# Keeping the last eight expert blocks' gelu outputs in SBUF between the PEER up and down passes, with the down pass taking blocks in rotated order

A Trainium2 kernel in raw Bass, reviewed for correctness before it was run.

## The reference

~~~python
import math
import jax, jax.numpy as jnp
from jax import lax
import numpy as np
D_MODEL = 1024
BATCH = 1
SEQ = 512
DEPTH = 1
DEC_BATCH = 1
DEC_SEQ = 256
PAST_LEN = 128
MIX_W = D_MODEL
ATT_W = MIX_W // 2
ATT_HEADS = 4
ATT_V_DIM = ATT_W // ATT_HEADS
ATT_QK_DIM = ATT_V_DIM // 2
ROT_DIM = ATT_QK_DIM // 4
ROPE_THETA = 500000.0
Q_BLOCK = 128
M_W = MIX_W - ATT_W
M_HEADS = 4
M_HEAD_DIM = M_W // M_HEADS
M_CHUNK = 128
CONV_K = 5
N_GATES = 4 * M_HEADS
SPLITS = (ATT_W, ATT_W, ATT_W, M_W, M_W, M_W, M_W, N_GATES)
PROJ_W = sum(SPLITS)
SPLIT_AT = tuple(sum(SPLITS[:j + 1]) for j in range(len(SPLITS) - 1))
PEER_HEADS = 8
PEER_QDIM = 256
PEER_HALF = PEER_QDIM // 2
N_KEYS = 128
N_EXPERTS = N_KEYS * N_KEYS
PEER_TOPK = 16
PEER_BLOCK = 128
PLE_DIM = 256
EPS = 1e-6
kernel_name = "hymba_diffattn_mlstm_peer_encoder"
def rms_norm(x, w):
    x32 = x.astype(jnp.float32)
    y = x32 * lax.rsqrt(jnp.mean(x32 * x32, axis=-1, keepdims=True) + EPS)
    return (y * w.astype(jnp.float32)).astype(x.dtype)
def rope_tables(seq):
    inv = ROPE_THETA ** (-jnp.arange(0, ROT_DIM, 2, dtype=jnp.float32) / ROT_DIM)
    ang = jnp.arange(seq, dtype=jnp.float32)[:, None] * inv[None, :]
    return jnp.cos(ang), jnp.sin(ang)
def apply_partial_rope(x, cos, sin):
    half = ROT_DIM // 2
    xf = x.astype(jnp.float32)
    c = cos[:, None, None, :]
    s = sin[:, None, None, :]
    x1 = xf[..., :half]
    x2 = xf[..., half:ROT_DIM]
    out = jnp.concatenate([x1 * c - x2 * s, x2 * c + x1 * s, xf[..., ROT_DIM:]], axis=-1)
    return out.astype(x.dtype)
def diff_attention(q, k, v, lam):
    b, s = q.shape[:2]
    nb = s // Q_BLOCK
    qb = jnp.moveaxis(q.reshape(b, nb, Q_BLOCK, ATT_HEADS, 2, ATT_QK_DIM), 1, 0)
    def block(qi):
        sc = jnp.einsum('bqhcd,bkhcd->bhcqk', qi, k).astype(jnp.float32)
        p = jax.nn.softmax(sc, axis=-1)
        a = p[:, :, 0] - lam * p[:, :, 1]
        return jnp.einsum('bhqk,bkhe->bqhe', a.astype(v.dtype), v)
    out = lax.map(block, qb)
    return jnp.moveaxis(out, 0, 1).reshape(b, s, ATT_HEADS, ATT_V_DIM)
def centered_conv(x, w):
    c = x.shape[-1]
    return lax.conv_general_dilated(
        x, w[:, None, :].astype(x.dtype), window_strides=(1,),
        padding=[(CONV_K // 2, CONV_K // 2)],
        dimension_numbers=('NWC', 'WIO', 'NWC'), feature_group_count=c)
def mlstm_scan(q, k, v, ig, fg):
    b, h, s, d = q.shape
    nc = s // M_CHUNK
    def chunks(t):
        return jnp.moveaxis(t.reshape(b, h, nc, M_CHUNK, *t.shape[3:]), 2, 0)
    logf = jax.nn.log_sigmoid(fg)
    lower = jnp.tril(jnp.ones((M_CHUNK, M_CHUNK), dtype=bool))
    def step(carry, xs):
        C, n, m = carry
        qc, kc, vc, ic, lfc = xs
        bcum = jnp.cumsum(lfc, axis=-1)
        dlog = jnp.where(lower, bcum[..., :, None] - bcum[..., None, :] + ic[..., None, :], -jnp.inf)
        inter = bcum + m[..., None]
        m_t = jnp.maximum(inter, jnp.max(dlog, axis=-1))
        w = jnp.exp(dlog - m_t[..., None])
        sc = jnp.exp(inter - m_t)
        wqk = w * jnp.einsum('bhtd,bhsd->bhts', qc, kc)
        num = sc[..., None] * jnp.einsum('bhtd,bhde->bhte', qc, C) + jnp.einsum('bhts,bhse->bhte', wqk, vc)
        den = sc * jnp.einsum('bhtd,bhd->bht', qc, n) + jnp.sum(wqk, axis=-1)
        h_out = num / jnp.maximum(jnp.abs(den), jnp.exp(-m_t))[..., None]
        b_last = bcum[..., -1]
        rel = b_last[..., None] - bcum + ic
        m_new = jnp.maximum(b_last + m, jnp.max(rel, axis=-1))
        dec = jnp.exp(rel - m_new[..., None])
        keep = jnp.exp(b_last + m - m_new)
        C_new = keep[..., None, None] * C + jnp.einsum('bhs,bhsd,bhse->bhde', dec, kc, vc)
        n_new = keep[..., None] * n + jnp.einsum('bhs,bhsd->bhd', dec, kc)
        return (C_new, n_new, m_new), h_out
    init = (jnp.zeros((b, h, d, d), jnp.float32), jnp.zeros((b, h, d), jnp.float32),
            jnp.zeros((b, h), jnp.float32))
    _, hs = lax.scan(step, init, (chunks(q), chunks(k), chunks(v), chunks(ig), chunks(logf)))
    return jnp.moveaxis(hs, 0, 2).reshape(b, h, s, d)
def mlstm_mixer(mq, mk, mv, mo, gates, conv_w, gain):
    b, s, _ = mq.shape
    qk = jax.nn.silu(centered_conv(jnp.concatenate([mq, mk], axis=-1), conv_w))
    mq, mk = jnp.split(qk, 2, axis=-1)
    def heads(t):
        return t.reshape(b, s, M_HEADS, M_HEAD_DIM).transpose(0, 2, 1, 3).astype(jnp.float32)
    q = heads(mq)
    k = heads(mk) * (M_HEAD_DIM ** -0.5)
    v = heads(mv)
    g = gates.astype(jnp.float32).transpose(0, 2, 1).reshape(b, 4, M_HEADS, s)
    i_f, f_f, i_b, f_b = g[:, 0], g[:, 1], g[:, 2], g[:, 3]
    h_fwd = mlstm_scan(q, k, v, i_f, f_f)
    flip = lambda t: jnp.flip(t, axis=2)
    h_bwd = flip(mlstm_scan(flip(q), flip(k), flip(v), flip(i_b), flip(f_b)))
    hsum = (h_fwd + h_bwd).transpose(0, 2, 1, 3)
    o = jax.nn.sigmoid(mo.astype(jnp.float32)).reshape(b, s, M_HEADS, M_HEAD_DIM)
    hn = rms_norm(o * hsum, gain.reshape(M_HEADS, M_HEAD_DIM))
    return hn.reshape(b, s, M_W).astype(mq.dtype)
def peer(xn, wq, subkeys, u, v):
    b, s, d = xn.shape
    t = b * s
    xf = xn.reshape(t, d)
    q = (xf @ wq).reshape(t, PEER_HEADS, 2, PEER_HALF)
    s1 = jnp.einsum('thd,hkd->thk', q[:, :, 0], subkeys[:, 0]).astype(jnp.float32)
    s2 = jnp.einsum('thd,hkd->thk', q[:, :, 1], subkeys[:, 1]).astype(jnp.float32)
    v1, i1 = lax.top_k(s1, PEER_TOPK)
    v2, i2 = lax.top_k(s2, PEER_TOPK)
    cand = (v1[..., :, None] + v2[..., None, :]).reshape(t, PEER_HEADS, PEER_TOPK * PEER_TOPK)
    sc, ci = lax.top_k(cand, PEER_TOPK)
    e1 = jnp.take_along_axis(i1, ci // PEER_TOPK, axis=-1)
    e2 = jnp.take_along_axis(i2, ci % PEER_TOPK, axis=-1)
    nblk = t // PEER_BLOCK
    idx = (e1 * N_KEYS + e2).reshape(nblk, PEER_BLOCK, PEER_HEADS * PEER_TOPK)
    g = jax.nn.softmax(sc, axis=-1).reshape(nblk, PEER_BLOCK, PEER_HEADS * PEER_TOPK)
    def block(args):
        xb, ib, gb = args
        a = jnp.einsum('td,tkd->tk', xb, u[ib]).astype(jnp.float32)
        act = (jax.nn.gelu(a, approximate=False) * gb).astype(xb.dtype)
        return jnp.einsum('tk,tkd->td', act, v[ib])
    out = lax.map(block, (xf.reshape(nblk, PEER_BLOCK, d), idx, g))
    return out.reshape(b, s, d)
def encoder_trunk(x, p, norm_mix, w_in, gate_bias, conv_qk, lambda_qk, attn_gain, mlstm_gain,
                  w_out, norm_ffn, peer_wq, peer_subkeys, peer_u, peer_v, norm_ple,
                  ple_w_gate, ple_w_proj, norm_final):
    b, s, _ = x.shape
    cos, sin = rope_tables(s)
    for li in range(DEPTH):
        lam_init = 0.8 - 0.6 * math.exp(-0.3 * li)
        lq = lambda_qk[li].astype(jnp.float32)
        lam = jnp.exp(jnp.sum(lq[0] * lq[1])) - jnp.exp(jnp.sum(lq[2] * lq[3])) + lam_init
        h = rms_norm(x, norm_mix[li])
        proj = h @ w_in[li]
        aq, ak, av, mq, mk, mv, mo, gt = jnp.split(proj, SPLIT_AT, axis=-1)
        aq = apply_partial_rope(aq.reshape(b, s, ATT_HEADS, 2, ATT_QK_DIM), cos, sin) * (ATT_QK_DIM ** -0.5)
        ak = apply_partial_rope(ak.reshape(b, s, ATT_HEADS, 2, ATT_QK_DIM), cos, sin)
        av = av.reshape(b, s, ATT_HEADS, ATT_V_DIM)
        att = diff_attention(aq, ak, av, lam)
        att = (rms_norm(att, attn_gain[li]) * (1.0 - lam_init)).reshape(b, s, ATT_W)
        mem = mlstm_mixer(mq, mk, mv, mo, gt + gate_bias[li], conv_qk[li], mlstm_gain[li])
        x = x + jnp.concatenate([att.astype(x.dtype), mem.astype(x.dtype)], axis=-1) @ w_out[li]
        x = x + peer(rms_norm(x, norm_ffn[li]), peer_wq[li], peer_subkeys[li], peer_u[li], peer_v[li])
        gate = jax.nn.sigmoid((rms_norm(x, norm_ple[li]) @ ple_w_gate[li]).astype(jnp.float32))
        x = x + ((p[li] @ ple_w_proj[li]).astype(jnp.float32) * gate).astype(x.dtype)
    return rms_norm(x, norm_final)
def setup_inputs(seed: int = 0) -> dict:
    key = jax.random.key(seed)
    ks = jax.random.split(key, 24)
    f32 = jnp.float32
    nrm = lambda k, shape, scale: jax.random.normal(k, shape, f32) * scale
    gain = lambda k, shape: 1.0 + 0.02 * jax.random.normal(k, shape, f32)
    f_bias = jnp.linspace(3.0, 6.0, M_HEADS, dtype=f32)
    zb = jnp.zeros((M_HEADS,), f32)
    gate_off = jnp.stack([zb, f_bias, zb, f_bias])
    gate_bias = (0.1 * jax.random.normal(ks[6], (DEPTH, 4, M_HEADS), f32) + gate_off).reshape(DEPTH, N_GATES)
    return {
        "x_prompt": nrm(ks[0], (BATCH, SEQ, D_MODEL), 1.0),
        "x_sample": nrm(ks[1], (DEC_BATCH, DEC_SEQ, D_MODEL), 1.0),
        "p_prompt": nrm(ks[2], (DEPTH, BATCH, SEQ, PLE_DIM), 1.0),
        "p_sample": nrm(ks[3], (DEPTH, DEC_BATCH, DEC_SEQ, PLE_DIM), 1.0),
        "norm_mix": gain(ks[4], (DEPTH, D_MODEL)),
        "w_in": nrm(ks[5], (DEPTH, D_MODEL, PROJ_W), D_MODEL ** -0.5),
        "gate_bias": gate_bias,
        "conv_qk": nrm(ks[7], (DEPTH, CONV_K, 2 * M_W), CONV_K ** -0.5),
        "lambda_qk": nrm(ks[8], (DEPTH, 4, ATT_QK_DIM), 0.1),
        "attn_gain": gain(ks[9], (DEPTH, ATT_V_DIM)),
        "mlstm_gain": gain(ks[10], (DEPTH, M_W)),
        "w_out": nrm(ks[11], (DEPTH, MIX_W, D_MODEL), MIX_W ** -0.5),
        "norm_ffn": gain(ks[12], (DEPTH, D_MODEL)),
        "peer_wq": nrm(ks[13], (DEPTH, D_MODEL, PEER_HEADS * PEER_QDIM), D_MODEL ** -0.5),
        "peer_subkeys": nrm(ks[14], (DEPTH, PEER_HEADS, 2, N_KEYS, PEER_HALF), PEER_HALF ** -0.5),
        "peer_u": nrm(ks[15], (DEPTH, N_EXPERTS, D_MODEL), D_MODEL ** -0.5),
        "peer_v": nrm(ks[16], (DEPTH, N_EXPERTS, D_MODEL), PEER_HEADS ** -0.5),
        "norm_ple": gain(ks[17], (DEPTH, D_MODEL)),
        "ple_w_gate": nrm(ks[18], (DEPTH, D_MODEL, D_MODEL), D_MODEL ** -0.5),
        "ple_w_proj": nrm(ks[19], (DEPTH, PLE_DIM, D_MODEL), PLE_DIM ** -0.5),
        "norm_final": gain(ks[20], (D_MODEL,)),
    }
def reference(x_prompt, x_sample, p_prompt, p_sample, norm_mix, w_in, gate_bias, conv_qk,
              lambda_qk, attn_gain, mlstm_gain, w_out, norm_ffn, peer_wq, peer_subkeys,
              peer_u, peer_v, norm_ple, ple_w_gate, ple_w_proj, norm_final):
    weights = (norm_mix, w_in, gate_bias, conv_qk, lambda_qk, attn_gain, mlstm_gain, w_out,
               norm_ffn, peer_wq, peer_subkeys, peer_u, peer_v, norm_ple, ple_w_gate,
               ple_w_proj, norm_final)
    y_prompt = encoder_trunk(x_prompt, p_prompt, *weights)
    y_sample = encoder_trunk(x_sample, p_sample, *weights)
    return (y_prompt, y_sample)
_drawn_inputs = setup_inputs
def setup_inputs(seed=0):
    import zlib
    import numpy as np
    out = dict(_drawn_inputs(seed))
    spreads = {}
    factors = {'attn_gain': 9.719,
     'mlstm_gain': 8.529,
     'norm_ffn': 9.068,
     'norm_ple': 64.0,
     'norm_final': 8.674}
    for name, (base, spread) in spreads.items():
        noise = np.random.default_rng([zlib.crc32(name.encode()), seed]).standard_normal(out[name].shape)
        drawn = base * np.exp(spread * noise) if base else spread * noise
        out[name] = __import__('jax').numpy.asarray(drawn.astype(out[name].dtype))
    for name, factor in factors.items():
        out[name] = (out[name] * factor).astype(out[name].dtype)
    return out
~~~

## The kernel before

This version passed the check below.

Parts that the change does not touch are left out, as marked.

~~~python
from contextlib import ExitStack
import concourse.bass as bass
from concourse import mybir
ALU = mybir.AluOpType
ACT = mybir.ActivationFunctionType
AX = mybir.AxisListType
F32 = mybir.dt.float32
U32 = mybir.dt.uint32
BF16 = mybir.dt.bfloat16
P = 128
D = 1024
DC = D // P
NT = 6
TOK = NT * P
H = 4
HALF = 8
QK = 64
PH = 8
K16 = 16
NSLOT = PH * K16
NCAND = 4 * K16 + (K16 - 4) * 4
EPS = 1e-6
LAM_INIT = 0.2
NEG = -3.0e38
NK = 128
NGATE = 16
FIRST_TILE = {"B": 4, "A": 0}
TILES = {"B": 2, "A": 4}
ORDER = ("B", "A")
SEQS = [(0, 4), (4, 2)]
ND = 4
DTOK = ND * P
TU = 8
PART = 32
UNITS = ND * P // TU
PARTS = DTOK // PART
GRP = 4
NGRP = NK // GRP
NS = 2
URING = 3
BLOCKS = [("mq", 1536), ("mk", 2048), ("mv", 2560), ("mo", 3072), ("aq", 0), ("ak", 512), ("av", 1024)]
GATE0 = 3584
NIN = len(BLOCKS)
PER_SEQ = NIN + 2 + 4
CHOICE_STEPS = 2 * PH + 1 + PH + 4 + 1
NORMS = ("mixB", "mixA", "ffnB", "ffnA", "pleA", "pleB", "finA", "finB")
NORM_TILES = {"mixB": 2, "mixA": 4, "ffnB": 2, "ffnA": 4, "pleA": 4, "pleB": 2, "finA": 4, "finB": 2}
ONCE = {"conv_done": 8, "silu_done": 8, "ps_done": 16, "pq_copied": 16, "nm_done": 8, "mem_squared": 8, "rope_done": 4,
        "gates_done": 2, "gates_copied": 2, "gate_abs": 1, "gate_exp": 1, "gate_ln": 1, "rows_done": 1,
        "cols_trans": 1, "cols_done": 2, "cvar": 2, "crstd": 2, "pads_made": 3}
def norms_before(k, event):
    earlier = NORMS[:NORMS.index(k)]
    tiles = sum(NORM_TILES[e] for e in earlier)
    return {"ssq": tiles, "var": tiles, "rstd": tiles, "hn": tiles, "trans": 2 * tiles, "hT": 2 * tiles}[event]
def mix0(s):
    return 2 * H + 2 * TILES[s]
def proj_end(s, i):
    return (4, 8)[i] if i < 2 else 2 * H + (i - 1) * TILES[s]
def mlstm_slots(s):
    nt = TILES[s]
    steps = [("bc", 0, 0)] + [("weights", 0, j) for j in range(nt)]
    for h in range(H):
        if h + 1 < H:
            steps.append(("bc", h + 1, 0))
        steps += [("out", h, t) for t in range(nt)]
        if h + 1 < H:
            steps += [("weights", h + 1, j) for j in range(nt)]
    n = 3 * nt
    return [steps[len(steps) * i // n:len(steps) * (i + 1) // n] for i in range(n)]
def choice_steps(i):
    return ([("keys", i, q) for q in range(2 * PH)] + [("cand", i, 0)] + [("best", i, h) for h in range(PH)]
            + [("look", i, k) for k in range(4)] + [("shift", i, 0)])
SECOND = choice_steps(1)
SEARCH_FIRST = choice_steps(0) + SECOND[:2 * PH] + [("scale", 0, 0)] + SECOND[2 * PH:]
DOTS = [("dot", r // P, r % P) for r in range(NS * NSLOT)]
# ... lines 76 to 106 left out
FIRST = 14
TILE_SLOTS = 27
# ... lines 109 to 137 left out
MIX_PLAN, LEFT = plan_mixing()
EARLY = dots_at(MIX_PLAN, [("slot", i) for i in range(3 * TILES["A"])])
LATER = [("cat", 0)] + [("out", g) for g in range(2 * TILES["A"])]
WIDE = EARLY + dots_at(MIX_PLAN, LATER + [("wq", q) for q in range(12)])
PLACES = row_places(EARLY, WIDE)
UP_PLAN, LEFT = plan_up(LEFT)
TAIL_SHARE = (5, 5, 5, 5, 5, 4, 2, 0)
TAIL_ROWS = sum(TAIL_SHARE)
LAST_ROWS = LEFT[len(LEFT) - TAIL_ROWS:]
TAIL_PLAN = [take(LAST_ROWS, n) for n in TAIL_SHARE]
LEFT = LEFT[:len(LEFT) - TAIL_ROWS]
DOWN_PLAN = [LEFT[len(LEFT) * n // (NK - 2):len(LEFT) * (n + 1) // (NK - 2)] for n in range(NK - 2)] + [[], []]
def hymba_layer(nc, x_a, x_b, pT_a, pT_b, norm_mix, w_in, gate_w, gate_b, conv_w, lambda_qk, attn_gain,
# ... lines 151 to 153 left out
    with ctx:
        def sb(name, shape, dt=F32):
            return ctx.enter_context(nc.sbuf_tensor(name, shape, dt))
        def sem(name):
            return ctx.enter_context(nc.semaphore(name))
        WORDS = 48176
# ... lines 160 to 178 left out
        X_AT, HT_AT, W_AT = 0, NT * D, NT * D + 4096
        PRE_AT = W_AT + 8192
        MT_AT = PRE_AT + 2 * H * 516
        VM_AT = MT_AT + 4096
        MO_AT = VM_AT + 4 * H * (P + 1)
        AV_AT = MO_AT + 2048
        WS_AT = AV_AT + 2048
        WBC_AT = WS_AT + 4096
        SEL_AT = WBC_AT + 1024
        NOW_AT = SEL_AT + 1024
        CAND_AT = NOW_AT + 2048
        XN_AT = CAND_AT + 2048
        ROW_AT = XN_AT + 2048
        assert ROW_AT + URING * D <= WORDS
        X = view(X_AT, NT, D)
        W = view(W_AT, 2, DC, 512)
# ... lines 195 to 235 left out
        UB_AT = VM_AT
# ... lines 237 to 241 left out
        gst = [view(W_AT + i * NK * PART, NK, PART) for i in range(2)]
        gst_a = view(WS_AT + 2048, 2, DTOK)
        gf = [view(HT_AT + i * GRP * DTOK, PARTS, GRP * PART) for i in range(2)]
        vbf = [arena[:, at:at + GRP * D].bitcast(BF16).rearrange("p (a k n) -> p a k n", a=2, k=GRP)
# ... lines 246 to 264 left out
        def tiny(*dims, dt=F32):
# ... lines 266 to 273 left out
            if len(dims) == 2:
                v = v.rearrange("p (a b) -> p a b", a=dims[0])
            elif len(dims) == 3:
                v = v.rearrange("p (a b c) -> p a b c", a=dims[0], b=dims[1])
            return v
# ... lines 279 to 285 left out
        ropet = tiny(4, 2, HALF)
        ssq = tiny(NT)
        var = tiny(NT)
        rstd = tiny(NT)
        lsum = tiny(2)
        lexp = tiny(2)
        nlam = tiny(1)
        acol = tiny(NT, 36)
        floor = tiny(NT, 36)
        den = tiny(2)
        rden = tiny(2)
        hsum = tiny(2, P)
        mss = tiny(NT * H)
        ass_ = tiny(NT * H)
        mrs = tiny(NT * H)
        ars = tiny(NT * H)
        nmax = tiny(2, 2)
        z = tiny(2, 2)
        rz = tiny(2)
        nl = tiny(1)
        PK = 3304
        pk = sb("pk", [P, PK])
        kp = [0]
        def peer_tiny(*dims, dt=F32):
# ... lines 310 to 317 left out
            if len(dims) == 2:
                v = v.rearrange("p (a b) -> p a b", a=dims[0])
            elif len(dims) == 3:
                v = v.rearrange("p (a b c) -> p a b c", a=dims[0], b=dims[1])
            return v
# ... lines 323 to 344 left out
        ps = ctx.enter_context(nc.psum_tensor("ps", [P, 8, 512], F32))
        x_ready = [sem(f"x_ready{t}") for t in range(NT)]
        w_ready = [sem(f"w_ready{i}") for i in range(2)]
        lam_ready, consts_ready, wbc_ready = sem("lam_ready"), sem("consts_ready"), sem("wbc_ready")
        mk, sel_made = sem("mk"), sem("sel_made")
        gw_ready = sem("gw_ready")
        N = {e: sem(f"norm_{e}") for e in ("ssq", "var", "rstd", "hn", "trans", "hT")}
        MIXER = ("gates_done", "gates_copied", "proj_done", "proj_copied", "rope_done", "qk_trans", "qk_copied",
# ... lines 353 to 358 left out
        Q = {s: {n: once[n] if n in ONCE else sem(f"{n}_{s}") for n in MIXER} for s in ORDER}
# ... lines 360 to 363 left out
        now_ready, chosen = sem("now_ready"), sem("chosen")
        best_ready, gate_e, gate_ready = sem("best_ready"), sem("gate_e"), sem("gate_ready")
        idx_ready = sem("idx_ready")
        row_ready = [sem(f"row_ready{i}") for i in range(6)]
# ... lines 368 to 370 left out
        u_ready = [sem(f"u_ready{i}") for i in range(4)]
        uh_done, u_split, up_done, gelu_done = sem("uh_done"), sem("u_split"), sem("up_done"), sem("gelu_done")
        ga_out = [sem("ga_out0"), sem("ga_out1")]
        tab_trans, tab_done = sem("tab_trans"), sem("tab_done")
        oh_step, oh_ready = sem("oh_step"), sem("oh_ready")
        g_mm, g_evac = sem("g_mm"), sem("g_evac")
        g_out = [sem("g_out0"), sem("g_out1")]
        v_ready = [sem(f"v_ready{i}") for i in range(4)]
        a_ready = [sem(f"a_ready{i}") for i in range(4)]
        gates_in = [sem("gates_in0"), sem("gates_in1")]
        vh_done, vl_done = sem("vh_done"), sem("vl_done")
        weighed, ah_done, act_done, dn_done = sem("weighed"), sem("ah_done"), sem("act_done"), sem("dn_done")
        x_done = sem("x_done")
        ple_ready = sem("ple_ready")
# ... lines 385 to 394 left out
        scr_s = nc.dram_tensor("scr_scores", (NT, P, 2 * PH, P), F32, kind="Internal").ap()
        scr_a = nc.dram_tensor("scr_gelu", (NK, P, DTOK), F32, kind="Internal").ap()
        scr_g = nc.dram_tensor("scr_gates", (PARTS, P, NK, PART), F32, kind="Internal").ap()
        v_blocks = peer_v.rearrange("(a b) d -> a b d", b=NK)
        def w_source(n):
            if n >= 2 * PER_SEQ:
# ... lines 401 to 419 left out
        SLOTS = {s: mlstm_slots(s) for s in ORDER}
        TOPK_TILE = (4, 5, 0, 1, 2, 3)
        @block.sync
        def _(sp):
# ... lines 424 to 438 left out
            sp.dma_start(convw, conv_w).then_inc(consts_ready, 16)
            sp.dma_start(again, attn_gain).then_inc(consts_ready, 16)
            sp.dma_start(mgain, mlstm_gain).then_inc(consts_ready, 16)
            sp.dma_start(ropet, rope.rearrange("(t p) a b -> p t a b", p=P)).then_inc(consts_ready, 16)
            sp.wait_ge(N["hn"], norms_before("mixA", "hn") + 4)
            sp.dma_start(lq, lambda_qk.rearrange("(o a) b -> o a b", o=1).to_broadcast([P, 4, QK])).then_inc(lam_ready, 16)
            for s in ORDER:
                nt = TILES[s]
                first = w_index(s, 0)
                for n in range(max(first, 2), first + NIN + 2):
                    load_block(n)
                if s == "A":
                    sp.wait_ge(Q[s]["bc_done"], H)
                    for t in range(4):
                        if t == 3:
                            sp.wait_ge(Q[s]["qk_trans"], 2 * nt)
                        load_x(t)
                sp.wait_ge(Q[s]["att_done"], nt * H)
                sp.wait_ge(Q[s]["cat_done"], 2 * nt)
                sp.dma_start(wbc, row_of(norm_ffn)).then_inc(wbc_ready, 16)
                if s == "A":
                    sp.wait_ge(Q[s]["out_done"], 2 * nt)
                sp.dma_start(subk[s], subkeysT).then_inc(subk_ready, 16)
                for n in range(first + NIN + 2, first + PER_SEQ):
                    load_block(n)
            for n in range(NK):
                if n >= 4:
                    sp.wait_ge(u_split, n - 3)
                sp.dma_start(uf[:, n % 4], uT[n]).then_inc(u_ready[n % 4], 16)
            def load_v(h):
                if h >= 4:
                    sp.wait_ge(vl_done, 2 * (h - 3))
                k = 2 * (h % 2)
                sp.dma_start(vf[h // 2 % 2][:, k:k + 2], v_blocks[:, 2 * h:2 * h + 2, :]).then_inc(v_ready[h % 4], 16)
            def load_a(h):
                if h >= 4:
                    sp.wait_ge(act_done, 2 * (h - 3))
                k = 2 * (h % 2)
                sp.dma_start(af[h // 2 % 2][:, k:k + 2], scr_a[2 * h:2 * h + 2].rearrange("k p n -> p k n")).then_inc(a_ready[h % 4], 16)
            def load_gates(g):
                if g >= 2:
                    sp.wait_ge(weighed, GRP * (g - 1))
                sp.dma_start(gf[g % 2], scr_g[:, :, g * GRP:(g + 1) * GRP].rearrange("s p k n -> p s (k n)")).then_inc(gates_in[g % 2], 16)
            sp.wait_ge(Q["A"]["ps_copied"], 2 * PH)
            for i in range(2):
                sp.wait_ge(score_out["A"][i], 16 * PH)
            load_v(0)
            load_v(1)
            sp.wait_ge(best_ready, NT)
            for i in range(2):
                sp.wait_ge(ga_out[i], 16 * GRP)
            for h in range(4):
                load_a(h)
            for i in range(2):
                sp.wait_ge(g_out[i], 16 * PARTS // 2)
            sp.wait_ge(g_mm, UNITS)
            load_gates(0)
            load_gates(1)
            sp.wait_ge(u_split, NK)
            load_v(2)
            load_v(3)
            for n in (2 * PER_SEQ, 2 * PER_SEQ + 1):
                load_block(n)
            for i in range(2):
                sp.wait_ge(ga_out[i], 16 * NK // 2)
            for g in range(2, NGRP):
                load_v(2 * g)
                load_a(2 * g)
                load_gates(g)
                load_v(2 * g + 1)
                load_a(2 * g + 1)
            sp.dma_start(wbc2, row_of(norm_ple)).then_inc(wbc_ready, 16)
            sp.wait_ge(act_done, NK)
            sp.dma_start(pT[:, :, 0:512], pT_a.rearrange("(c p) n -> p c n", p=P)).then_inc(ple_ready, 16)
            sp.dma_start(wp, ple_w_proj.rearrange("(c p) n -> p c n", p=P)).then_inc(ple_ready, 16)
            sp.dma_start(pT[:, :, 512:TOK], pT_b.rearrange("(c p) n -> p c n", p=P)).then_inc(ple_ready, 16)
            sp.dma_start(wbc3, row_of(norm_final)).then_inc(fin_ready, 16)
            for t in range(NT):
                sp.wait_ge(y_ready, t + 1)
                dst = y_a if t < 4 else y_b
                r = (t if t < 4 else t - 4) * P
                sp.dma_start(dst[r:r + P, :], yt[:, t % 4]).then_inc(y_out[t // 4], 16)
            sp.wait_ge(y_out[0], 16 * 4)
            sp.wait_ge(y_out[1], 16 * 2)
        @block.gpsimd
        def _(pool):
            g = nc.gpsimd
            g.memset(ident[:], 0.0).then_inc(mk, 1)
            g.iota(iota16, pattern=[[1, K16]], base=0, channel_multiplier=0,
                   allow_small_or_imprecise_dtypes=True).then_inc(mk, 1)
            g.iota(iota_f, pattern=[[1, NK]], base=0, channel_multiplier=0,
                   allow_small_or_imprecise_dtypes=True).then_inc(mk, 1)
            g.memset(sel, 0.0).then_inc(mk, 1)
            pool.wait_ge(mk, 4)
            g.affine_select(out=ident[:], in_=ident[:], compare_op=ALU.not_equal, fill=1.0, base=0,
                            pattern=[[-1, P]], channel_multiplier=1).then_inc(mk, 1)
            g.tensor_copy(iota_pairs, iota_f.unsqueeze(2).to_broadcast([P, NK, 2])).then_inc(mk, 1)
            g.tensor_copy(iota16_pairs, iota16.unsqueeze(2).to_broadcast([P, K16, 2])).then_inc(mk, 1)
# ... lines 537 to 559 left out
            def gather(r):
                place, free, _ = PLACES[r]
                i, k = divmod(r % (NS * NSLOT), NSLOT)
                if k == 0 and r < NS * NSLOT:
                    pool.wait_ge(idx_ready, i + 1)
                if free:
# ... lines 566 to 582 left out
            for i, slot in enumerate(SLOTS["A"]):
                for kind, h, j in slot:
                    if kind == "weights":
                        masks("A", h, j)
                while sent < EARLY and (PLACES[sent][1] == 0 or slot_of[PLACES[sent][1] - 1] < i):
                    gather(sent)
                    sent += 1
# ... lines 590 to 609 left out
        def _(pe):
# ... lines 611 to 732 left out
            def attend(s):
                q, nt = Q[s], TILES[s]
                MU = nt * H
# ... lines 736 to 842 left out
            def up(n):
                pe.wait_ge(u_split, n + 1)
                if n >= 2:
                    pe.wait_ge(gelu_done, n - 1)
                for c in range(DC):
                    for w, x in ((uh, xh), (uh, xl), (ul, xh)):
# ... lines 849 to 876 left out
            assert units == UNITS
            pe.wait_ge(gelu_done, NK)
            pe.wait_ge(g_evac, UNITS)
            pe.wait_ge(tab_done, 3 * ND)
            for n in range(NK):
                b, k = n // GRP % 2, n % GRP
                pe.wait_ge(vl_done, n + 1)
                pe.wait_ge(act_done, n + 1)
                for t in range(ND):
                    for pa, pv in ((0, 0), (0, 1), (1, 0)):
# ... lines 887 to 907 left out
        def _(act):
            a = nc.scalar
            def norm(k, tiles, scratch, loaded=0, ready=None):
# ... lines 911 to 924 left out
                root(len(tiles) - 1)
            def norm_copies(k, n, into, first=0):
                for i in range(2 * n):
                    t, half = first + i // 2, i % 2
# ... lines 929 to 931 left out
            def take_projection(s, i, grp):
                q, nt = Q[s], TILES[s]
                name = BLOCKS[i][0]
                for f in range(4 if name in ("mq", "mk") else nt):
                    act.wait_ge(q["proj_done"], grp + 1)
                    src = ps[:, 2 + grp % 4, :]
                    if name in ("mq", "mk"):
                        c = f + (4 if name == "mk" else 0)
                        a.activation(pre[s][:, c, 2:2 + nt * P], src[:, 0:nt * P], ACT.Copy).then_inc(q["proj_copied"], 1)
                    elif name == "mv":
                        a.activation(vm[s][:, f, :, 0:P], src.rearrange("p (h e) -> p h e", h=H), ACT.Copy).then_inc(q["proj_copied"], 1)
                    else:
# ... lines 944 to 961 left out
            def mixing_slots(s, fill):
                q, t0, nt = Q[s], FIRST_TILE[s], TILES[s]
                def mlstm_exps(h, j):
                    act.wait_ge(q["bc_done"], h + 1)
                    if h >= 1 and j == 0:
                        act.wait_ge(q["num_done"], nt * h)
                    for d in range(2):
# ... lines 969 to 977 left out
                for slot, between in enumerate(SLOTS[s]):
# ... lines 979 to 985 left out
                    if slot < 2 * nt:
                        if slot >= 2:
                            act.wait_ge(q["qk_trans"], slot - 1)
                        elif slot == 0:
                            act.wait_ge(q["conv_done"], ONCE["conv_done"] * (s == "A") + 2 * H)
                        a.activation(stg[s][:, slot % 2], src, ACT.Copy).then_inc(q["proj_copied"], 1)
# ... lines 992 to 996 left out
            def attend(s):
                q, t0, nt = Q[s], FIRST_TILE[s], TILES[s]
                MU = nt * H
# ... lines 1000 to 1044 left out
            def queries(s):
# ... lines 1046 to 1055 left out
                for h in range(2 * PH):
                    act.wait_ge(q["pq_done"], h + 1)
                    if h >= 2:
                        act.wait_ge(q["ps_done"], ONCE["ps_done"] * (s == "A") + h - 1)
                    elif h == 0:
                        act.wait_ge(subk_ready, 16 * (1 + ORDER.index(s)))
                    a.activation(qT[s][:, h % 2], ps[:, 2 + h % 2, 0:nt * P], ACT.Copy).then_inc(q["pq_copied"], 1)
                    if h >= 1:
                        take_scores(h - 1)
                    if h == 1 and s == "A":
                        act.wait_ge(N["hT"], norms_before(k, "hT") + 2 * nt)
                        a.activation(xh, hT[s], ACT.Copy).then_inc(x_split, 1)
                    if h == 2 * PH - 2 and s == "A":
                        for n in range(2):
                            cast_u(n)
# ... lines 1071 to 1085 left out
            def background(steps):
                for kind, i, k in steps:
                    if kind == "cand" and i + 1 < NT and i != 1:
                        load_scores(i + 1)
                    elif kind == "shift":
                        act.wait_ge(best_ready, i + 1)
                        a.activation(gate, bestv.rearrange("p a b -> p (a b)"), ACT.Exp).then_inc(gate_e, 1)
                    elif kind == "coef":
                        act.wait_ge(dots_done, i + 1)
                        a.activation(coef[:, i], dots[:, i], ACT.Gelu).then_inc(coef_gelu, 1)
            def nothing(point, n):
                pass
# ... lines 1098 to 1102 left out
            forget("B")
            act.wait_ge(lam_part, 2)
            a.activation(lexp, lsum, ACT.Exp).then_inc(lam_part, 1)
            for i in range(1, 3):
                grp = take_projection("B", i, grp)
            columns("B")
            grp = take_projection("B", 3, grp)
            mixing_slots("B", nothing)
            attend("B")
            act.wait_ge(consts_ready, 16 * 4)
            mix_out("B")
            queries("B")
            load_scores(0)
            grp = 0
            for i in range(2):
                grp = take_projection("A", i, grp)
                if i == 0:
                    forget("A")
            for c in range(2 * H):
                background(MIX_PLAN["conv", c])
            early = len(MIX_PLAN["middle", 0]) // 2
            grp = take_projection("A", 2, grp)
            background(MIX_PLAN["middle", 0][:early])
            columns("A")
            grp = take_projection("A", 3, grp)
            background(MIX_PLAN["middle", 0][early:])
            mixing_slots("A", lambda point, n: background(MIX_PLAN[point, n]))
            attend("A")
            mix_out("A")
            queries("A")
            for t in range(2 * PH):
                background(MIX_PLAN["wq", t])
            def gelu(n):
                if n >= 2:
                    act.wait_ge(ga_out[n % 2], 16 * (n // 2))
                act.wait_ge(up_done, n + 1)
                a.activation(gst_a[:, n % 2], ps[:, n % 2, :], ACT.Gelu).then_inc(gelu_done, 1)
                act.wait_ge(gelu_done, n + 1)
                act.dma_start(scr_a[n], gst_a[:, n % 2]).then_inc(ga_out[n % 2], 16)
            def evacuate(u):
                p = u // 4
                act.wait_ge(g_mm, u + 1)
                if u % 4 == 0 and p >= 2:
                    act.wait_ge(g_out[p % 2], 16 * (p // 2))
                for b in range(2):
                    at = TU * (u % 4) + 4 * b
                    ins = a.activation(gst[p % 2][:, :, at:at + 4].rearrange("p k t -> p t k"),
                                       ps[:, 2 + 2 * (u % 2) + b, :].rearrange("p (t k) -> p t k", t=4), ACT.Copy)
                ins.then_inc(g_evac, 1)
                if u % 4 == 3:
                    act.wait_ge(g_evac, u + 1)
                    act.dma_start(scr_g[p], gst[p % 2]).then_inc(g_out[p % 2], 16)
            act.wait_ge(x_split, 2)
            load_scores(2)
            cast_u(2)
            units = 0
            for n in range(NK):
                if n + 3 < NK:
                    cast_u(n + 3)
                gelu(n)
                while units < UNITS and unit_slot(units) < n:
                    evacuate(units)
                    units += 1
                background(UP_PLAN[n])
            def cast_v(n):
                b, k = n // GRP % 2, n % GRP
                if n % 2 == 0:
                    act.wait_ge(v_ready[n // 2 % 4], 16 * (n // 8 + 1))
                if n >= 2 * GRP:
                    act.wait_ge(dn_done, n - 2 * GRP + 1)
                a.activation(vbf[b][:, 0, k], vf[b][:, k], ACT.Copy).then_inc(vh_done, 1)
            def cast_product(n):
                b, k = n // GRP % 2, n % GRP
                act.wait_ge(weighed, n + 1)
                a.activation(abf[b][:, 0, k], af[b][:, k], ACT.Copy).then_inc(ah_done, 1)
            act.wait_ge(up_done, NK)
            act.wait_ge(dots_done, NS)
# ... lines 1180 to 1195 left out
            act.wait_ge(row_used, 2 * NS * NSLOT)
            norm("pleB", range(4, NT), junk2)
            gates_of(7, 8)
            norm_copies("pleB", 2, hT_all, 4)
            act.wait_ge(pp_used, 8)
            norm("finA", range(4), junk2)
            gates_of(8, 12)
            norm("finB", range(4, NT), junk2, ready=(pp_used, 11, 1))
        @block.vector
        def _(dve):
# ... lines 1206 to 1211 left out
            def variance(k, tiles, i):
# ... lines 1213 to 1215 left out
                v.reciprocal(var[:, c], var[:, c]).then_inc(N["var"], 1)
            def scaled(k, tiles, i, gain, loads, into):
                t = tiles[i]
                dve.wait_ge(N["rstd"], norms_before(k, "rstd") + i + 1)
                if i == 0 and k in ("finA", "finB"):
                    dve.wait_ge(fin_ready, 16)
                elif i == 0:
                    dve.wait_ge(wbc_ready, 16 * loads)
                if k == "pleB":
                    dve.wait_ge(N["trans"], norms_before("pleA", "trans") + 2 * (i + 3))
                elif k == "finB":
                    dve.wait_ge(y_out[0], 16 * 4)
                elif k != "finA" and i >= 2:
                    dve.wait_ge(N["trans"], norms_before(k, "trans") + 2 * (i - 1))
                elif k == "mixA":
                    dve.wait_ge(N["trans"], norms_before("mixB", "trans") + 2 * (i + 1))
                v.scalar_tensor_tensor(into[:, t % 4 if k in ("finA", "finB") else i % 2], X[:, t], rstd[:, t:t + 1], gain,
                                       ALU.mult, ALU.mult).then_inc(y_ready if k in ("finA", "finB") else N["hn"], 1)
            def norm(k, tiles, gain, loads, into):
                ahead = 2 if len(tiles) > 4 else 0
                for i in range(ahead):
                    variance(k, tiles, i)
                for i in range(len(tiles) + 1):
                    if i + ahead < len(tiles):
                        variance(k, tiles, i + ahead)
                    if i >= 1:
                        scaled(k, tiles, i - 1, gain, loads, into)
            def gate_rows(s):
                q = Q[s]
# ... lines 1245 to 1275 left out
            KSCALE = float(P) ** -0.5
            def mixing_slots(s, fill):
# ... lines 1278 to 1319 left out
                for slot, between in enumerate(SLOTS[s]):
                    if 1 <= slot <= 2 * nt:
                        rotate(slot - 1)
                    for kind, h, j in between:
                        if kind == "weights":
                            mlstm_weights(h, j)
                        elif kind == "out":
                            mlstm_out(h, j)
                    fill("slot", slot)
            def attend(s, fill):
                q, nt = Q[s], TILES[s]
                MU = nt * H
# ... lines 1332 to 1388 left out
            def queries(s, fill):
# ... lines 1390 to 1395 left out
                for h in range(2 * PH):
                    if h == 2 and s == "A":
                        dve.wait_ge(x_split, 1)
                        v.tensor_tensor(xl, hT[s], xh, ALU.subtract).then_inc(x_split, 1)
# ... lines 1400 to 1409 left out
            def background(plan):
                for kind, i, k in plan:
                    if kind == "keys":
# ... lines 1413 to 1416 left out
                        if k == 2 * PH - 1:
                            last.then_inc(chosen, 1)
                    elif kind == "cand":
                        dve.wait_ge(chosen, i + 1)
                        link(v.tensor_copy(topb.rearrange("p h a r u -> p (h a r) u"),
# ... lines 1422 to 1425 left out
                        link(v.tensor_tensor(cand[:, :, 4 * K16:NCAND].rearrange("p h (i j) -> p h i j", j=4),
                                             topv[:, :, 0, 4:K16].unsqueeze(3).to_broadcast([P, PH, K16 - 4, 4]),
                                             topv[:, :, 1, 0:4].unsqueeze(2).to_broadcast([P, PH, K16 - 4, 4]), ALU.add))
                    elif kind == "best":
                        last = top16(bestv[:, k], bestc[:, k], cand[:, k])
                        if k == PH - 1:
                            link(last)
                    elif kind == "look":
                        half, e = ((0, e1), (1, e2))[k // 2]
                        if k % 2 == 0:
# ... lines 1436 to 1451 left out
                        else:
# ... lines 1453 to 1455 left out
                            link(v.tensor_reduce(e.rearrange("p (s u) -> p s u", u=2), found.rearrange("p s r u -> p s u r"), AX.X, ALU.add))
                    elif kind == "shift":
                        if i < NS:
                            link(v.scalar_tensor_tensor(rank, e1, float(NK), e2, ALU.mult, ALU.add))
                            v.tensor_copy(idx[:, i], rank).then_inc(idx_ready, 1)
                        link(v.tensor_copy(gsum, bestv[:, :, 0]))
                        v.tensor_tensor(bestv, bestv, gsum.unsqueeze(2).to_broadcast([P, PH, K16]), ALU.subtract).then_inc(best_ready, 1)
                    elif kind == "scale":
                        dve.wait_ge(gate_e, i + 1)
                        g3 = gate.rearrange("p (h n) -> p h n", h=PH)
                        link(v.tensor_reduce(gsum, g3, AX.X, ALU.add))
                        link(v.reciprocal(gsum, gsum))
                        into = gate_of[:, i].rearrange("p (h n) -> p h n", h=PH) if i < NS else g3
                        v.tensor_tensor(into, g3, gsum.unsqueeze(2).to_broadcast([P, PH, K16]), ALU.mult).then_inc(gate_ready, 1)
                        dve.wait_ge(gate_ready, i + 1)
                    elif kind == "tables":
                        dve.wait_ge(tab_trans, i + 1)
                        v.tensor_copy(gT[:, 0], ps[:, 6, 2 * P:3 * P]).then_inc(tab_done, 1)
# ... lines 1474 to 1476 left out
                        dve.wait_ge(tab_done, i * 3 + 3)
                    elif kind == "dot":
                        r = NSLOT * i + k
                        place, _, uses = PLACES[r]
# ... lines 1481 to 1483 left out
                        if k == NSLOT - 1:
                            dve.wait_ge(row_used, r + 1)
                            v.memset(rz, 0.0).then_inc(dots_done, 1)
                    elif kind == "coef":
                        dve.wait_ge(coef_gelu, i + 1)
                        v.tensor_tensor(coef[:, i], coef[:, i], gate_of[:, i], ALU.mult).then_inc(coef_done, 1)
                    elif kind == "row":
                        r = NSLOT * i + k
                        place, _, uses = PLACES[NS * NSLOT + r]
# ... lines 1493 to 1536 left out
            fill("middle", 0)
            mixing_slots("A", fill)
            attend("A", fill)
            mix_out("A", fill)
            queries("A", fill)
            def build(u):
                j = u % (P // TU)
                if u >= 2:
                    dve.wait_ge(g_mm, u - 1)
                units = oh[:, u % 2]
                every_key = iota_pairs.unsqueeze(1).to_broadcast([P, TU // 2, NK, 2])
                def over_keys(table):
                    pairs = table[:, TU * j:TU * j + TU].rearrange("p (t u) -> p t u", u=2)
                    return pairs.unsqueeze(2).to_broadcast([P, TU // 2, NK, 2])
                v.tensor_tensor(units[:, 1], every_key, over_keys(eT[:, 1]), ALU.is_equal).then_inc(oh_step, 1)
                v.tensor_tensor(units[:, 0], every_key, over_keys(eT[:, 0]), ALU.is_equal).then_inc(oh_ready, 1)
                dve.wait_ge(oh_step, u + 1)
                for part in range(2):
                    v.tensor_tensor(units[:, 2 + part], units[:, 1], over_keys(gT[:, part]), ALU.mult).then_inc(oh_ready, 1)
            units = 0
            for n in range(NK):
                if n + 2 < NK:
                    split_u(n + 2)
                tables = [step for step in UP_PLAN[n] if step[0] == "tables"]
                background(tables)
                while units < UNITS and unit_slot(units) <= n:
                    build(units)
                    units += 1
                background([step for step in UP_PLAN[n] if step[0] != "tables"])
            def weigh(n):
                b, k = n // GRP % 2, n % GRP
                if k == 0:
                    dve.wait_ge(gates_in[b], 16 * (n // GRP // 2 + 1))
                if n % 2 == 0:
                    dve.wait_ge(a_ready[n // 2 % 4], 16 * (n // 8 + 1))
                x3 = af[b][:, k].rearrange("p (s n) -> p s n", s=PARTS)
                v.tensor_tensor(x3, x3, gf[b][:, :, k * PART:(k + 1) * PART], ALU.mult).then_inc(weighed, 1)
            def split_product(n):
                b, k = n // GRP % 2, n % GRP
                dve.wait_ge(ah_done, n + 1)
                v.tensor_tensor(abf[b][:, 1, k], af[b][:, k], abf[b][:, 0, k], ALU.subtract).then_inc(act_done, 1)
            def split_v(n):
                b, k = n // GRP % 2, n % GRP
                dve.wait_ge(vh_done, n + 1)
                v.tensor_tensor(vbf[b][:, 1, k], vf[b][:, k], vbf[b][:, 0, k], ALU.subtract).then_inc(vl_done, 1)
            for n in range(3):
                split_v(n)
            for n in range(2):
                weigh(n)
            for n in range(NK):
                if n + 2 < NK:
                    weigh(n + 2)
                if n + 3 < NK:
                    split_v(n + 3)
                split_product(n)
                background(DOWN_PLAN[n])
            dve.wait_ge(dn_done, NK)
            for t in range(ND):
                for half in range(2):
                    x = X[:, t, half * 512:half * 512 + 512]
                    ins = v.tensor_tensor(x, ps[:, 2 * t + half, :], x, ALU.add)
                ins.then_inc(x_done, 1)
            def gated(lo, hi, first, count):
                for g in range(lo, hi):
                    i, t = (g - 2 * first) // count, first + (g - 2 * first) % count
                    dve.wait_ge(pg_sig, g + 1)
                    if g >= 2:
                        dve.wait_ge(pp_used, g - 1)
# ... lines 1605 to 1611 left out
            dve.wait_ge(row_used, 2 * NS * NSLOT)
            norm("pleB", range(4, NT), wbc2, 4, hn2)
            gated(7, 8, 0, 4)
            norm("finA", range(4), wbc3, 1, yt)
            gated(8, 12, 4, 2)
            norm("finB", range(4, NT), wbc3, 1, yt)
def kernel(**inputs):
    import numpy as np
# ... lines 1620 to 1653 left out
    args = [nc.dram_tensor(k, a.shape, mybir.dt.from_np(a.dtype), kind="ExternalInput").ap() for k, a in arrays.items()]
    args += [nc.dram_tensor(k, (n, D), F32, kind="ExternalOutput").ap() for k, n in (("y_a", 4 * P), ("y_b", 2 * P))]
# ... lines 1656 to 1659 left out
~~~

## The change

The up pass used to write every gelu block to the DRAM scratch `scr_a`, and the down pass read every block back. This version leaves the last `KEPT = 8` blocks in SBUF: ScalarE writes them straight into the two `af` buffers from which the down pass works. The down pass then starts with those blocks, so position n handles key `(n - KEPT) % NK`, and the loads of values, gates and gelu outputs follow that rotation. This removes eight stores and eight block reloads, and the down pass need not wait for a DRAM round trip of gelu outputs before it starts.

~~~diff
--- before.py
+++ after.py
@@ -36,8 +36,9 @@
 PARTS = DTOK // PART
 GRP = 4
 NGRP = NK // GRP
 NS = 2
+KEPT = 2 * GRP
 URING = 3
 BLOCKS = [("mq", 1536), ("mk", 2048), ("mv", 2560), ("mo", 3072), ("aq", 0), ("ak", 512), ("av", 1024)]
 GATE0 = 3584
 NIN = len(BLOCKS)
@@ -468,28 +469,24 @@
             def load_v(h):
                 if h >= 4:
                     sp.wait_ge(vl_done, 2 * (h - 3))
                 k = 2 * (h % 2)
-                sp.dma_start(vf[h // 2 % 2][:, k:k + 2], v_blocks[:, 2 * h:2 * h + 2, :]).then_inc(v_ready[h % 4], 16)
+                key = (2 * h - KEPT) % NK
+                sp.dma_start(vf[h // 2 % 2][:, k:k + 2], v_blocks[:, key:key + 2, :]).then_inc(v_ready[h % 4], 16)
             def load_a(h):
-                if h >= 4:
-                    sp.wait_ge(act_done, 2 * (h - 3))
-                k = 2 * (h % 2)
-                sp.dma_start(af[h // 2 % 2][:, k:k + 2], scr_a[2 * h:2 * h + 2].rearrange("k p n -> p k n")).then_inc(a_ready[h % 4], 16)
+                sp.wait_ge(act_done, 2 * (h - 3))
+                k, key = 2 * (h % 2), 2 * h - KEPT
+                sp.dma_start(af[h // 2 % 2][:, k:k + 2], scr_a[key:key + 2].rearrange("k p n -> p k n")).then_inc(a_ready[h % 4], 16)
             def load_gates(g):
                 if g >= 2:
                     sp.wait_ge(weighed, GRP * (g - 1))
-                sp.dma_start(gf[g % 2], scr_g[:, :, g * GRP:(g + 1) * GRP].rearrange("s p k n -> p s (k n)")).then_inc(gates_in[g % 2], 16)
+                key = (GRP * g - KEPT) % NK
+                sp.dma_start(gf[g % 2], scr_g[:, :, key:key + GRP].rearrange("s p k n -> p s (k n)")).then_inc(gates_in[g % 2], 16)
             sp.wait_ge(Q["A"]["ps_copied"], 2 * PH)
             for i in range(2):
                 sp.wait_ge(score_out["A"][i], 16 * PH)
             load_v(0)
             load_v(1)
-            sp.wait_ge(best_ready, NT)
-            for i in range(2):
-                sp.wait_ge(ga_out[i], 16 * GRP)
-            for h in range(4):
-                load_a(h)
             for i in range(2):
                 sp.wait_ge(g_out[i], 16 * PARTS // 2)
             sp.wait_ge(g_mm, UNITS)
             load_gates(0)
@@ -499,9 +496,9 @@
             load_v(3)
             for n in (2 * PER_SEQ, 2 * PER_SEQ + 1):
                 load_block(n)
             for i in range(2):
-                sp.wait_ge(ga_out[i], 16 * NK // 2)
+                sp.wait_ge(ga_out[i], 16 * (NK - KEPT) // 2)
             for g in range(2, NGRP):
                 load_v(2 * g)
                 load_a(2 * g)
                 load_gates(g)
@@ -1132,14 +1129,19 @@
             queries("A")
             for t in range(2 * PH):
                 background(MIX_PLAN["wq", t])
             def gelu(n):
-                if n >= 2:
+                kept = n - (NK - KEPT)
+                if kept == 0:
+                    act.wait_ge(best_ready, NT)
+                if kept < 0 and n >= 2:
                     act.wait_ge(ga_out[n % 2], 16 * (n // 2))
                 act.wait_ge(up_done, n + 1)
-                a.activation(gst_a[:, n % 2], ps[:, n % 2, :], ACT.Gelu).then_inc(gelu_done, 1)
-                act.wait_ge(gelu_done, n + 1)
-                act.dma_start(scr_a[n], gst_a[:, n % 2]).then_inc(ga_out[n % 2], 16)
+                into = gst_a[:, n % 2] if kept < 0 else af[kept // GRP][:, kept % GRP]
+                a.activation(into, ps[:, n % 2, :], ACT.Gelu).then_inc(gelu_done, 1)
+                if kept < 0:
+                    act.wait_ge(gelu_done, n + 1)
+                    act.dma_start(scr_a[n], gst_a[:, n % 2]).then_inc(ga_out[n % 2], 16)
             def evacuate(u):
                 p = u // 4
                 act.wait_ge(g_mm, u + 1)
                 if u % 4 == 0 and p >= 2:
@@ -1566,10 +1568,12 @@
             def weigh(n):
                 b, k = n // GRP % 2, n % GRP
                 if k == 0:
                     dve.wait_ge(gates_in[b], 16 * (n // GRP // 2 + 1))
-                if n % 2 == 0:
-                    dve.wait_ge(a_ready[n // 2 % 4], 16 * (n // 8 + 1))
+                if n < KEPT:
+                    dve.wait_ge(gelu_done, NK - KEPT + n + 1)
+                elif n % 2 == 0:
+                    dve.wait_ge(a_ready[n // 2 % 4], 16 * (n // 8))
                 x3 = af[b][:, k].rearrange("p (s n) -> p s n", s=PARTS)
                 v.tensor_tensor(x3, x3, gf[b][:, :, k * PART:(k + 1) * PART], ALU.mult).then_inc(weighed, 1)
             def split_product(n):
                 b, k = n // GRP % 2, n % GRP
~~~

## The check

The check is the build for the chip, then a run in the instruction-level simulator with its race detector on. The run must end, and the outputs must be finite and agree with the reference within bounds. The ways it can end:

A. it passes
B. a data race: two accesses to the same memory (SBUF, PSUM or DRAM) that nothing orders, a PSUM bank conflict among them
C. a semaphore race: a wait that different increments can meet, or an increment or clear that is not ordered with a wait and can change what the wait sees
D. deadlock or hang: instructions wait on each other for ever, whether the build finds the cycle, the simulator stops, or the run times out
E. NaN or inf turns up in an output or on the way
F. wrong values: finite, but they differ from the reference by more than the check allows
G. a read of memory that was never written or still holds another tile's data, or an access out of bounds
H. the build refuses the kernel: no space, an operand or instruction that the hardware rules do not allow, or a check of the builder such as low-precision accumulation
I. the chip stops the program with an error

## The review, before the run

**Ownership of `af` (the riskiest place).** The first writer used to be SP's `load_a(0..3)`. It ran after `score_out["A"]`, `best_ready >= NT` and, through SP's program order, after the u-load loop had waited for `u_split >= 124`. The first writer is now ScalarE at `gelu(120)`.
- The explicit guard moved along: `if kept == 0: act.wait_ge(best_ready, NT)`.
- `gelu(120)` also waits `up_done >= 121`. That implies `u_split >= 121`, so VectorE has finished up-steps through 117.
- `af` cannot alias `uf`: with 127 loaded at `u_split >= 124`, all four `uf` slots were still live when the old loads ran.
- `oh` is guarded separately, by `g_mm`, for the gates loads.
- The old wait names the top-k scratch as the previous owner. All search steps come before the `shift` that raises `best_ready`.
- The score stores should be ordered on ScalarE because it reloads those scores itself in `load_scores(2)`. That body is not shown.

**Deadlock at the new wait.** The sixth `best_ready` comes from VectorE's up plan. If it came at step 122 or later, VectorE would need casts that ScalarE has not issued. With `FIRST = 14` and `TILE_SLOTS = 27`, the fourth tile's tables appear to fall near step 95. ScalarE's own `shift` step also waits for the same count. The new wait should already be satisfied.

**Handover to the down pass.** `gelu(120+n)` raises `gelu_done` to 121+n, and `weigh(n)` for n < 8 waits for `NK - KEPT + n + 1` = 121+n. Only ScalarE increments it, once per block, so PE's waits (`gelu_done, n - 1` and `NK`) still hold.

**Index rotation.**
- Position p < 8 reads `af[p // 4][:, p % 4]`, and key 120+p was written to that same place.
- `load_v(0..3)` takes keys 120, 122, 124, 126, then h = 4 takes key 0.
- `load_gates(0)` and `(1)` take 120:124 and 124:128, then g = 2 takes 0:4.
- `load_a(4)` takes 0:2 and `load_a(63)` takes 118:120.
- Every start is even or a multiple of four, so no slice crosses 128. All three operands agree on the key at each position.

**`a_ready`.** The first increment on each semaphore now comes from h = 4..7. Position 8 waits `16 * (8 // 8)` = 16, position 16 waits 32, and position 127 (odd) relies on 126. `load_a(h)` waits `act_done >= 2*(h-3)`, which covers both blocks of h-4 in the same half-buffer. `act_done` follows `ah_done`, so both readers have finished.

**`ga_out` and DRAM.** Stores happen for n = 0..119, 60 per semaphore. SP waits `16 * (NK - KEPT) // 2` = 960 = 16*60 before the first `load_a`. Rows 120..127 of `scr_a` are neither written nor read. A forgotten wait for 1024 in an unshown line would hang, but the visible users are consistent.

**Waits dropped from SP.** `best_ready` no longer precedes `load_gates`. `g_mm >= UNITS` still implies it: the units need the tables, which need the gates of all four A tiles, which need `best_ready`. `g_out` still orders the read of `scr_g`.

**Reuse of `gst_a`.** Kept blocks do not touch it. Blocks 0..119 still wait for the store two blocks earlier. The old version also left the last two stores unwaited on ScalarE, so the change adds no new reuse hazard among the lines shown.

**Shapes and numerics.** `af[b][:, k]` and `ps[:, n % 2, :]` are both 128 by 512, and the Gelu is the same function. The kept values skip only a bit-preserving DRAM trip. The PSUM sum over keys runs in a different order, which changes fp32 rounding only.

**Least trusted:** the earlier write to `af` in `gelu`, because the `af` layout and `load_scores` are not shown.

A 0.88, B 0.05, C 0.01, D 0.03, E 0.003, F 0.015, G 0.007, H 0.004, I 0.001

Forecast: A.

## The result

The version passed the check. It also gave the right result on a Trainium2 chip.

## Which parts matter

Each of these was run through the same check:

- the change without its part at lines 472 to 477 (from `sp.dma_start(vf[h // 2 % 2][:, k:k + 2], v_blocks[:, 2 * h:2 * h + 2, `) of the kernel before: produced NaN or inf ("NonfiniteError: scr_gelu has 131072 nan elements, 100%")
- the change without its part at lines 481 to 481 (from `sp.dma_start(gf[g % 2], scr_g[:, :, g * GRP:(g + 1) * GRP].rearrange("`) of the kernel before: gave wrong values ("output 0 (1, 512, 1024): relative error 6.606e-01 (under 2e-2 is asked for); farthest at (0, 140, 226): 19.725923538208008 for -12.639870643615723 / output 1 (1, 256, 1024): relative error 1.504e-05 (under 2e-2 is asked for); farthest at (0, 111, 234): -2.447226047515869 for -2.4454376697540283")
- the change without its part at lines 1136 to 1571 (from `if n >= 2:`) of the kernel before: deadlocked ("DeadlockException: Deadlock detected! / simulate(): machine quiescent with 52 timeline(s) still parked — deadlock: /   core 0 I-14998: parked on SemWait { wait: SyncWait { sync_type: semaphore, id: 243, ant_name: Some("weighed"), wait_mode: sem_ge_imm, wait_value: Some(1), wait_reg: None }, receive_overhead_ns: 8 }")

## Why

The rotation is safe because every operand of a position names the same key, and because `af` changes writers behind counted waits. Runs with parts left out decide several of these points. The rest is read from the code.

**Gelu rows.** Blocks 120 to 127 never reach `scr_a`, since `gelu` issues its store only under `if kept < 0`. The new `load_a` reads `key = 2 * h - KEPT`, so h = 4..63 covers rows 0 to 119 exactly. With lines 472 to 477 put back, h = 60..63 would read rows 120 to 127. The check then reported `scr_gelu has 131072 nan elements, 100%`. That count is two blocks of 128 by 512, the size of one `load_a`.

**Gates.** `key = (GRP * g - KEPT) % NK` gives groups 0 and 1 the keys 120 to 127. With the old line, position p took the gates of key p against the gelu and value rows of key p - 8. Output 0 was then off by 6.606e-01, while output 1 stayed at 1.504e-05. That fits the code: the dense passes cover `ND = 4` tiles, which are output 0.

**Handover to `weigh`.** For n < 8, `weigh(n)` waits `gelu_done` at `NK - KEPT + n + 1`, the count that `gelu(120 + n)` raises. With the old bodies of `gelu` and `weigh` put back, the check deadlocked:
- VectorE's first `weigh(0)` waits for `a_ready[0]` at 16, ahead of any `split_product`.
- On SP the first increment of that semaphore is now `load_a(4)`, which comes after `sp.wait_ge(act_done, 2 * (h - 3))`, here 2.
- Only `split_product`, later on VectorE, raises `act_done`. So `weigh(0)` waits for a load that itself waits for work behind `weigh(0)`.
- The reported wait, `weighed` at 1, matches `cast_product(0)` on ScalarE, which is stuck behind `weigh(0)`.

**The shifted count.** `16 * (n // 8)` drops one increment because h = 0..3 are gone. The old `+ 1` would make position 8 wait for 32. That needs `load_a(8)`, which needs `act_done` at 10, and so position 8 itself: another deadlock (not run).

**Reuse of `af`.** `load_a(4)` overwrites `af[0][:, 0:2]`, the home of positions 0 and 1. `act_done` at 2 says both are finished. `split_product` raises it after waiting for `ah_done`, so both readers are done.

**First write of `af`.** ScalarE now writes it after `act.wait_ge(best_ready, NT)` and `up_done` at 121. The old loads ran before SP's waits for all of `g_out` and for `g_mm` at `UNITS`. So those two waits did not guard the first fill of `af` in the old version either. The new write can come up to three up-blocks earlier: 121 splits are required instead of 124.

**Scratch completion.** Sixty stores per semaphore give 960, which is `16 * (NK - KEPT) // 2`. The old 1024 could never be reached, so SP would hang there (not run).

**Not settled.** No run removes the `best_ready` wait alone, so it is open whether that guard is needed or whether `up_done` already implies it. The aliasing of `af` is not visible in the printed lines; the clean run with the race detector stands in for it. No timing was shown.

## On a chip

The version also gave the right result on a Trainium2 chip, so for that run the outcome is known. The Trainium skill's page "DMA: Bandwidth & Descriptors" warns that two DMAs in flight on one semaphore can satisfy a wait early. By the code, `load_a(8)` waits for `act_done` at 10, after the data of `load_a(4)` was used, so each `a_ready` semaphore has one load in flight.

## The review in hindsight

The forecast was right. The deciding steps were the index table for gelu rows, values and gates, and the recount of `a_ready` from h = 4..7 with "Position 8 waits `16 * (8 // 8)` = 16". Two of the left-out-part runs broke exactly the agreement that the table checks, and the third broke the handover that the review counted as 121+n. The match of 960 to 60 stores also closed the SP hang.

The point named least trusted, the earlier write to `af`, was closed partly by inference. The estimate that the fourth tile's tables fall "near step 95", which the review used for the deadlock question at the new wait, does not follow from printed lines alone, and the review hedged it with "appear". A further hint on `af` was printed: the old `load_a(0)` to `load_a(3)` stood before the waits for `g_out` and `g_mm`, which suggests, without proving it, that `af` does not share memory with the gate units.

## What to carry to other kernels

When a loop's order is rotated, list for each operand the key it holds at each position. One operand left in the old order can give finite wrong values, or a read of scratch that is no longer written. When the first loads of a ring are replaced by another producer, recount every wait on the ring's semaphore and move the first positions to the new producer's semaphore. Otherwise the consumer may wait for a load that is itself gated on the consumer's progress.
